# A change to a kernel

A Trainium2 kernel in raw Bass. Each change is traced through the code before it is run; then its result is given, and at the end why.

## The inputs

From the reference program:

~~~python
D_MODEL = 2048
BATCH = 1
SEQ = 256
DEPTH = 1
DEC_BATCH = 8
DEC_SEQ = 1
PAST_LEN = 2048
PAGE_SIZE = 128
D_CONV = D_MODEL // 2
CONV_W = 3
N_HEADS = 8
DK = D_MODEL // 32
DV = 2 * DK
QK_W = N_HEADS * 2 * DK
V_W = N_HEADS * DV
ROT_DIM = DK // 4
ROPE_THETA = 500000.0
N_MEM = 256
MEM_HEADS = 4
MEM_HD = D_MODEL // 8
CROSS_W = MEM_HEADS * MEM_HD
N_BRANCH = 3
N_KEYS = 128
N_EXPERTS = N_KEYS * N_KEYS
PEER_HEADS = 8
PEER_TOPK = 16
D_KEY = 256
Q_BLOCK = 128
PEER_BLOCK = 128
EPS = 1e-6
NEG_INF = -1e30
IN_WIDTHS = (D_CONV, D_CONV, D_CONV, QK_W, QK_W, V_W, CROSS_W, N_BRANCH * D_MODEL)
IN_COLS = sum(IN_WIDTHS)
SPLIT_POINTS = tuple(int(s) for s in np.cumsum(IN_WIDTHS)[:-1])
kernel_name = "hybrid_conv_diffattn_mem_peer_step"
~~~

The reference program's inputs, by name, type and shape:

~~~text
x_prompt: float32 [1, 256, 2048]
x_sample: float32 [8, 1, 2048]
mem_prompt: float32 [1, 256, 2048]
cache_k: float32 [1, 160, 128, 8, 128]
cache_v: float32 [1, 160, 128, 8, 128]
page_table: int32 [8, 16]
state_conv: float32 [1, 8, 2, 1024]
cache_mem_k: float32 [1, 8, 256, 4, 256]
cache_mem_v: float32 [1, 8, 256, 4, 256]
norm1_w: float32 [1, 2048]
w_in: float32 [1, 2048, 13312]
conv_w: float32 [1, 3, 1024]
q_norm_w: float32 [1, 64]
k_norm_w: float32 [1, 64]
lambda_q1: float32 [1, 64]
lambda_k1: float32 [1, 64]
lambda_q2: float32 [1, 64]
lambda_k2: float32 [1, 64]
subln_w: float32 [1, 128]
mem_norm_w: float32 [1, 2048]
w_mem_kv: float32 [1, 2048, 2048]
mq_norm_w: float32 [1, 256]
mk_norm_w: float32 [1, 256]
w_conv_out: float32 [1, 1024, 2048]
w_diff_out: float32 [1, 1024, 2048]
w_cross_out: float32 [1, 1024, 2048]
w_o: float32 [1, 2048, 2048]
norm2_w: float32 [1, 2048]
w_peer_q: float32 [1, 2048, 2048]
sub_keys: float32 [1, 2, 128, 128]
peer_u: float32 [1, 16384, 2048]
peer_v: float32 [1, 16384, 2048]
~~~

## The kernel

This version passes the check below. Parts that the changes do not touch are left out, as marked.

~~~python
from contextlib import ExitStack, contextmanager
import numpy as np
import concourse.bass as bass
from concourse import mybir
F32 = mybir.dt.float32
I32 = mybir.dt.int32
U32 = mybir.dt.uint32
ALU = mybir.AluOpType
ACT = mybir.ActivationFunctionType
X = mybir.AxisListType.X
ds = bass.ds
P = 128
D = 2048
KC = D // P
TP, TS = 256, 8
NT = TP + TS
DC = D // 2
BC = DC // P
HEADS, DK, DV = 8, 64, 128
# ... lines 20 to 22 left out
NKEY, PH, TOPK = 128, 8, 16
# ... lines 24 to 26 left out
BLK = 256
NR = 2
# ... lines 29 to 31 left out
        self.eng, self.sem, self.base, self.k = eng, sem, 0, 0
    def run(self, ins):
        ins.then_inc(self.sem, 1)
        self.k += 1
    def settle(self):
        self.eng.wait_ge(self.sem, self.base + self.k)
# ... lines 38 to 43 left out
    def loop(self, n, per):
        base, k = self.base, self.k
        with self.eng.Fori(0, n) as i:
            self.base, self.k = base + (i * per + k), 0
            yield i
            assert self.k == per, f"the body has {self.k} steps, not {per}"
        self.base, self.k = base, k + n * per
def build(nc, A, O):
# ... lines 52 to 62 left out
    peer_u, peer_v = A["peer_u"][0], A["peer_v"][0]
# ... lines 64 to 67 left out
    with ctx:
        def sb(name, shape, dt=F32):
            return ctx.enter_context(nc.sbuf_tensor("sb_" + name, shape, dt))
        def sem(name):
            return ctx.enter_context(nc.semaphore(name))
        ps = ctx.enter_context(nc.psum_tensor("ps", [P, 8, 512], F32))
        wring = sb("wring", [P, NR, KC, BLK])
        bregion = sb("bregion", [P, 4096])
# ... lines 76 to 79 left out
        mkv = sb("mkv", [P, 2, 2 * DC])
        S = sb("S", [P, TS, PAGES, 2 * HEADS])
# ... lines 82 to 87 left out
        oflat = oreg[:, :, :].rearrange("p a b -> p (a b)")
# ... lines 89 to 91 left out
        cflat = conv[:, :, :].rearrange("p a b -> p (a b)")
        PART = 8
        temp = [ring4[:, :, :].rearrange("p a b -> p (a b)"), bregion[:, :]]
        x_rows, h2_rows = rows[:, :, 0:D], rows[:, :, D:2 * D]
        cs_rows = Ad[:, :, :, :].rearrange("p a b c -> p (a b c)")
        n2_w, sk_rows = mkv[:, 0, :], mkv[:, 1, 0:2 * P].rearrange("p (c d) -> p c d", c=2)
        skT = mkv[:, 1, 2 * P:4 * P].rearrange("p (c d) -> p c d", c=2)
        sq_mkv = mkv[:, :, :].rearrange("p a b -> p (a b)")
        kpages = [ring4[:, n, :] for n in range(4)] + [sq_mkv[:, n * DC:(n + 1) * DC] for n in range(4)]
        ring_flat = ring4[:, :, :].rearrange("p a b -> p (a b)")
        scores = cflat[:, 0:3 * 2 * PH * NKEY].rearrange("p (t n) -> p t n", t=3)
        work = S[:, :, :, :].rearrange("p a b c -> p (a b c)")
        colrows, lam4 = work[0:72, 0:P], work[:, P:P + 4 * DK].rearrange("p (a n) -> p a n", a=4)
        mask = work[:, 0:2 * TP].rearrange("p (t n) -> p t n", t=2)
        sg = work[:, 1024:1024 + 2 * NT].rearrange("p (s n) -> p s n", s=2)
# ... lines 107 to 139 stand in the diff
        PV = 2 + PAGES - DP
        weighed = work[:, 0:DC]
        own_heads = [sq_mkv[0:n, o:o + DC] for n, o in ((MH, 2 * DC), (HEADS, 3 * DC))]
        ident = sb("ident", [P, P])
# ... lines 144 to 151 left out
        stat = sb("stat", [P, 64])
# ... lines 153 to 157 left out
        Ad_f, Sm_f = cs_rows, Sm[:, :, :, :].rearrange("p a b c -> p (a b c)")
        tmpm = small[:, 0:3, :].rearrange("p a b -> p (a b)")[:, 0:NT]
        names = """consts x_in x_clear mem_in cols_in st_in small_in lam_in rope_in pt_in x_ss x_scaled xT_full xT_taken
            cols_full cols_ready st_full chunk_full chunk_taken tr_full rows_taken kprod_ready
            scores_clear q_ready qk_stored q_scratch kpage_used token_done conv_ready cs_full cs_rows
            conv_stored sqrt_in sqrt_out mk_ready mkv_stored self_full self_in max_full max_diag mb_full
            exp_in exp_out sum_in sum_full a_ready attn_staged tt_full qk_T s_full sm_ready exp_ready
# ... lines 165 to 170 stand in the diff
        s = {n: sem(n) for n in names}
        w_landed = [sem(f"w_landed{i}") for i in range(NR)]
        bw_landed = [sem(f"bw_landed{i}") for i in range(NR)]
        k_landed = [sem(f"k_landed{i}") for i in range(8)]
# ... lines 175 to 185 stand in the diff
        def _(sp):
            sp.dma_start(colrows[0:16, :], A["norm1_w"][0].rearrange("(k p) -> k p", p=P)).then_inc(s["cols_in"], 16)
            sp.dma_start(colrows[16:32, :], A["mem_norm_w"][0].rearrange("(k p) -> k p", p=P)).then_inc(s["cols_in"], 16)
            sp.dma_start(colrows[32:56, :], A["conv_w"][0].rearrange("w (k p) -> (w k) p", p=P)).then_inc(s["cols_in"], 16)
            sp.dma_start(colrows[56:72, :], A["norm2_w"][0].rearrange("(k p) -> k p", p=P)).then_inc(s["cols_in"], 16)
            sp.dma_start(x_rows[:, 0:2, :], A["x_prompt"][0].rearrange("(t p) d -> p t d", p=P)).then_inc(s["x_in"], 16)
            sp.dma_start(x_rows[0:TS, 2, :], A["x_sample"].rearrange("b t d -> (b t) d")).then_inc(s["x_in"], 16)
            def fetch(r, src, col):
                sp.dma_start(wring[:, r], src[:, :, ds(col, BLK)]).then_inc(w_landed[r], 16)
            def stream(n, src, col, c0, before):
                for r in range(NR):
                    if before:
                        sp.wait_ge(s[before[0]], before[1] - 2 * (NR - 1 - r))
                    fetch(r, src, col + r * BLK)
                with sp.Fori(0, n // NR - 1) as i:
                    for r in range(NR):
                        sp.wait_ge(s["chunk_full"], i * (2 * NR) + (c0 + 2 * r + 2))
# ... lines 203 to 206 left out
            def gate_weights(b, n, r, i=0):
                sp.wait_ge(s["y_full"], i * (2 * NR) + (16 * b + 2 * n - 2))
                fetch(r, w_in, i * (NR * BLK) + (gate_col[b] + n * BLK))
            def branch_weights(b, n, r, i=0):
                sp.dma_start(bwring[:, r], w_br[b][:, :, ds(i * (NR * BLK) + n * BLK, BLK)]).then_inc(bw_landed[r], 16)
            for b in range(3):
                if b == 0:
                    for r in range(NR):
                        sp.wait_ge(s["chunk_full"], C_O - 2 * (NR - 1 - r))
                        fetch(r, w_in, gate_col[b] + r * BLK)
                    sp.wait_ge(s["chunk_full"], C_O)
# ... lines 218 to 224 left out
                    sp.wait_ge(s["attn_done"], 2)
# ... lines 226 to 230 left out
                else:
                    for r in range(NR):
                        gate_weights(b, r, r)
                        branch_weights(b, r, r)
                    with sp.Fori(0, 8 // NR - 1) as i:
                        for r in range(NR):
                            gate_weights(b, NR + r, r, i)
# ... lines 238 to 248 stand in the diff
            st = Steps(pool, s["pool_done"])
# ... lines 250 to 257 stand in the diff
            st_rows = ring4[0:2 * TS, 0, :]
            pool.dma_start(st_rows, A["state_conv"][0].rearrange("b t c -> (b t) c")).then_inc(s["st_in"], 16)
            for dst, name in ((qn_w, "q_norm_w"), (kn_w, "k_norm_w"), (mq_w, "mq_norm_w"), (mk_w, "mk_norm_w")):
                pool.dma_start(dst[:, :], A[name][0:1, :].to_broadcast([P, dst.shape[1]])).then_inc(s["small_in"], 16)
# ... lines 262 to 264 left out
            pool.dma_start(h2_rows[:, 0:2, :], A["mem_prompt"][0].rearrange("(t p) d -> p t d", p=P)).then_inc(s["mem_in"], 16)
            pool.dma_start(rope[:, :, :], rope_tab).then_inc(s["rope_in"], 16)
            st(nc.gpsimd.memset(ident[:, :], 0.0))
# ... lines 268 to 277 left out
            def load_pages(i, g):
                par, half = g // 4 % 2, g % 2
                if g % 4 == 0:
                    b = i * 2 + g // 4
                    pool.wait_ge(s["token_done"], i * 2 + (g // 4 + 1))
                    pool.dma_start(qb[:, par, :], q_dram[ds(b, 1), :].to_broadcast([P, DC])).then_inc(qb_landed[par], 16)
# ... lines 284 to 288 left out
            def multiply_pages(i, g):
                par, half = g // 4, g % 2
# ... lines 291 to 354 left out
            pool.dma_start(x_rows[:, 0:2, :], A["x_prompt"][0].rearrange("(t p) d -> p t d", p=P)).then_inc(s["x_again"], 16)
            pool.dma_start(x_rows[0:TS, 2, :], A["x_sample"].rearrange("b t d -> (b t) d")).then_inc(s["x_again"], 16)
            st(nc.gpsimd.iota(iota_i, pattern=[[1, TOPK]], base=0, channel_multiplier=0))
# ... lines 358 to 361 left out
            pool.dma_start(n2_w, A["norm2_w"][0:1, :].to_broadcast([P, D])).then_inc(s["n2_in"], 16)
            pool.dma_start(sk_rows, A["sub_keys"][0].rearrange("c k d -> k c d")).then_inc(s["sk_in"], 16)
            pool.wait_ge(s["h2_ready"], 1)
            pool.dma_start(h2_dram, h2_rows[0:TS, 2, :]).then_inc(s["h2_scratch"], 16)
# ... lines 366 to 407 stand in the diff
            mm = nc.tensor.matmul
            pe.wait_ge(s["consts"], 1)
            pe.wait_ge(s["cols_in"], 64)
            nc.tensor.transpose(ps[:, 0, 0:72], colrows, ident[0:72, 0:72]).then_inc(s["cols_full"], 1)
            pe.wait_ge(s["st_in"], 16)
            for j in range(BC):
                last = nc.tensor.transpose(ps[:, 1, j * 16:(j + 1) * 16], ring4[0:16, 0, j * P:(j + 1) * P], ident[0:16, 0:16])
            last.then_inc(s["st_full"], 1)
            def transpose_rows(src, k, bank, tiles):
                for t, (first, n) in enumerate(tiles):
                    last = nc.tensor.transpose(ps[:, bank, first:first + n], src[0:n, t, k * P:(k + 1) * P], ident[0:n, 0:n])
                return last
            pe.wait_ge(s["x_scaled"], 1)
            for k in range(KC):
                if k >= 4:
                    pe.wait_ge(s["xT_taken"], k - 3)
                transpose_rows(x_rows, k, 4 + k % 4, TILES).then_inc(s["xT_full"], 1)
            pe.wait_ge(s["xT_taken"], KC)
            def chunk(r, c, n, rhs):
                pe.wait_ge(s["chunk_taken"], n + 1)
                for k in range(KC):
                    last = mm(ps[:, (2 * r + c) % 4, 0:NT], wring[:, r, k, c * P:(c + 1) * P], rhs[:, k, :], start=(k == 0), stop=(k == KC - 1))
                last.then_inc(s["chunk_full"], 1)
            def linear(g0, n_blocks, c0, rhs, turn=None):
                with pe.Fori(0, n_blocks // NR) as i:
                    for r in range(NR):
                        pe.wait_ge(w_landed[r], i * 16 + 16 * (g0 // NR + 1))
# ... lines 435 to 441 left out
            def turner(c0, m0):
                def turn(q, m):
                    pe.wait_ge(s["chunk_taken"], m + (c0 + 4 + 1))
                    pe.wait_ge(s["rows_taken"], m + (m0 + 1))
                    for t, (first, n) in enumerate(TILES):
                        last = nc.tensor.transpose(ps[0:n, 4 + q % 2, t * P:(t + 1) * P], zst[:, q % 2, first:first + n], ident[:, :])
# ... lines 448 to 458 left out
            def conv_state():
                pe.wait_ge(s["conv_ready"], 1)
                pe.wait_ge(s["rows_taken"], 32 + 2)
                for j in range(BC):
                    last = nc.tensor.transpose(ps[0:2 + TS, 4 + j // 4, (j % 4) * P:(j % 4 + 1) * P], conv[:, BC + j, TP - 2:NT], ident[:, :])
# ... lines 464 to 522 left out
            def attention(n_heads, base, w):
# ... lines 524 to 526 left out
                with pe.Fori(0, n_heads // 2) as i:
# ... lines 528 to 536 left out
                    for u in range(2):
                        pe.wait_ge(s["qk_T"], i * 2 + (base + u + 1))
                        T = temp[u][:, 6 * w:6 * w + 1024]
# ... lines 540 to 588 left out
            def columns(i, k, kind):
# ... lines 590 to 592 left out
                for h in range(BC):
                    last = mm(ps[:, 3, ds(i * (4 * BC) + ((1 - kind) * 64 + k * BC + h), 1)], src[:, h * P:(h + 1) * P], ones[0:n, 0:1], start=True, stop=True)
# ... lines 595 to 630 left out
            for k in range(KC):
                if k >= 4:
                    pe.wait_ge(s["h2T_taken"], k - 3)
                transpose_rows(x_rows, k, 4 + k % 4, TILES).then_inc(s["h2T_full"], 1)
            pe.wait_ge(s["h2T_taken"], KC)
            pe.wait_ge(s["sk_in"], 16)
            for c in range(2):
                last = nc.tensor.transpose(ps[:, 6, c * P:(c + 1) * P], sk_rows[:, c, :], ident[:, :])
            last.then_inc(s["sk_full"], 1)
            pe.wait_ge(s["sk_ready"], 1)
            def score(q, m):
                pe.wait_ge(s["chunk_taken"], m + (C_PQ + 4 + 1))
                pe.wait_ge(s["rows_taken"], m + (R_PQ + 1))
                for t, (first, n) in enumerate(TILES):
                    last = mm(ps[0:n, 4 + q % 2, t * P:(t + 1) * P], zst[:, q % 2, first:first + n], skT[:, q % 2, :], start=True, stop=True)
                last.then_inc(s["tr_full"], 1)
            linear(G_PQ, 8, C_PQ, hT, score)
            pe.wait_ge(s["rows_taken"], 64 + 2)
            pe.wait_ge(s["chunk_taken"], 104 + 4)
            pe.wait_ge(s["zero_ready"], 1)
            def add_zero(t, start, stop):
                n = TILES[t][1]
                for q in range(4):
# ... lines 654 to 687 stand in the diff
            A_ = nc.scalar.activation
            act.sem_inc(s["chunk_taken"], 4)
            act.sem_inc(s["gate_done"], 2)
            junk = cflat[:, 0:D]
            def square_sums(tiles):
                for col, src, n in tiles:
                    st(A_(junk[0:n], src, ACT.Square, accum_out=stat[0:n, col:col + 1]))
            def root(n, ap):
                act.wait_ge(s["sqrt_in"], n)
                st(A_(ap, ap, ACT.Sqrt))
# ... lines 698 to 722 left out
            def to_rows(n_chunks, c0, m0, out, col):
                act.wait_ge(s["rows_taken"], m0 + 2)
                with st.loop(n_chunks // 4, 12) as i:
                    for q in range(4):
# ... lines 727 to 730 left out
                        at = ds(i * (4 * P) + (col + q * P), P)
                        st.run(A_(out[:, 0:2, at], ps[:, 4 + q % 2, 0:2 * P].rearrange("p (t n) -> p t n", t=2), ACT.Copy))
                        st(A_(out[0:TS, 2, at], ps[0:TS, 4 + q % 2, 2 * P:3 * P], ACT.Copy))
                        act.sem_inc(s["rows_taken"], 1)
# ... lines 735 to 778 left out
            def attention(n_heads, base, w, srcs, out, n_rows, scale):
                T0 = 6 * w
                tt = 512 * (w // P)
                with st.loop(n_heads // 2, 2 * (3 + 1 + n_rows + 1 + 1)) as i:
# ... lines 783 to 792 left out
                    for u in range(2):
                        act.wait_ge(s["sm_ready"], i * 2 + (base + u + 1))
                        for n in range(n_rows):
                            dst = temp[u][:, T0 + tt + n * 256:T0 + tt + (n + 1) * 256]
                            src = dst if n_rows == 4 else flat(u)[:, tt + n * 256:tt + (n + 1) * 256]
                            st.run(A_(dst, src, ACT.Exp, scale=scale, bias=stat[:, 16 * u + 4 + n:16 * u + 5 + n],
                                      accum_out=stat[:, 16 * u + 8 + n:16 * u + 9 + n]))
# ... lines 800 to 834 left out
            for k in range(KC):
                act.wait_ge(s["h2T_full"], k + 1)
                st(A_(hT[:, k, :], ps[:, 4 + k % 4, 0:NT], ACT.Copy, scale=cols[:, 56 + k:57 + k]))
                act.sem_inc(s["h2T_taken"], 1)
            act.wait_ge(s["x1_rows"], 1)
            square_sums([(t, x_rows[0:n, t, :], n) for t, (_, n) in enumerate(TILES)])
            act.sem_inc(s["n2_ss"], 1)
# ... lines 842 to 871 stand in the diff
            V = nc.vector
            TT, TSC, STT, CP, RED, REC = V.tensor_tensor, V.tensor_scalar, V.scalar_tensor_tensor, V.tensor_copy, V.tensor_reduce, V.reciprocal
            def signal(name, n=1):
                dve.sem_inc(s[name], n)
# ... lines 876 to 878 left out
            signal("rows_taken", 2)
# ... lines 880 to 913 left out
            def rows_from(n_chunks, m0, out, add=False):
                with st.loop(n_chunks // 4, 8) as i:
                    for q in range(4):
                        dve.wait_ge(s["tr_full"], i * 4 + (m0 + q + 1))
                        at = ds(i * (4 * P) + q * P, P)
                        src = ps[:, 4 + q % 2, 0:2 * P].rearrange("p (t n) -> p t n", t=2)
                        own = ps[0:TS, 4 + q % 2, 2 * P:3 * P]
# ... lines 921 to 1215 left out
            def merge(b, first, n):
                with st.loop(n // 4, 8) as i:
                    for q in range(4):
                        dve.wait_ge(s["gate_done"], i * 4 + (16 * b + first + q + 3))
                        dve.wait_ge(s["y_full"], i * 4 + (16 * b + first + q + 1))
                        at = ds(i * (4 * NT) + (BC + first + q) * NT, NT)
# ... lines 1222 to 1262 left out
            def best16(rows_of):
                for values, _, src, _ in rows_of:
                    st.run(V.max(values[:, 0:8], src))
                st.settle()
                for values, places, src, rest in rows_of:
                    st.run(V.max_index(places[:, 0:8], values[:, 0:8], src))
                    st.run(V.match_replace(rest, values[:, 0:8], src, -3e38))
                st.settle()
                for values, _, _, rest in rows_of:
                    st.run(V.max(values[:, 8:16], rest))
                st.settle()
# ... lines 1274 to 1384 stand in the diff
         ("conv_sample", (1, 8, 2, 1024))]
def rope_table():
    half = DK // 8
    freq = np.float32(500000.0) ** (-np.arange(half, dtype=np.float32) / np.float32(half))
# ... lines 1389 to 1391 left out
    return np.ascontiguousarray(tab.reshape(3, P, 2 * half).transpose(1, 0, 2))
def kernel(**inputs):
# ... lines 1394 to 1396 left out
    arrays, A, O = {}, {}, {}
    for name, a in list(inputs.items()) + [("rope_tab", rope_table())]:
        a = np.ascontiguousarray(a)
        arrays[f"in_{name}_dram"] = a
        A[name] = nc.dram_tensor(f"in_{name}_dram", a.shape, mybir.dt.from_np(a.dtype), kind="ExternalInput").ap()
    for name, shape in _OUTS:
        O[name] = nc.dram_tensor(f"out_{name}_dram", shape, F32, kind="ExternalOutput").ap()
# ... lines 1404 to 1406 left out
~~~

## The check

Each version is built for the chip and then run in the instruction-level simulator with its race detector on. The run must end, and the outputs must be finite and agree with the reference within bounds. A version can fail by a data race, a semaphore race, a deadlock, NaN or inf, wrong values, a read of memory that it has not written, or a refusal by the build. The simulator fills memory that was never written with NaN and refuses most reads of bytes that still belong to an earlier tile.

## Change 1, to the kernel above

~~~diff
--- before.py
+++ after.py
@@ -107,33 +107,33 @@
         rt = ring4[:, :, :].rearrange("p a b -> p (a b)")
         top_v, top_i = [mkv[:, 1, n:n + 3 * 256].rearrange("p (t n) -> p t n", t=3) for n in (4 * P, 4 * P + 3 * 256)]
         top_i = top_i.bitcast(U32)
-        top_f = rt[:, 0:256]
+        top_f, part_f, pick = rt[:, 0:32], rt[:, 32:64], rt[:, 64:96]
+        part_i = rt[:, 96:112].bitcast(U32)
+        shifted = rt[:, 112:240]
         win_v, win_p = [rt[:, n:n + 3 * P].rearrange("p (t n) -> p t n", t=3) for n in (256, 640)]
         win_p = win_p.bitcast(U32)
-        part_i, part_f = rt[:, 1024:1152].bitcast(U32), rt[:, 1152:1408]
-        pick = rt[:, 1408:1664]
         iota_i, iota_f = rt[:, 1664:1680].bitcast(I32), rt[:, 1680:1696]
         idx_f = rt[:, 1696:1824]
         idx_all = rt[:, 1824:2208].bitcast(I32).rearrange("p (t n) -> p t n", t=3)
         idx_flat = rt[:, 1824:2208].bitcast(I32)
         gates = rt[:, 2208:2592].rearrange("p (t n) -> p t n", t=3)
-        uidx = rt[:, 2824:2824 + 3 * TOPK].bitcast(I32).rearrange("p (s n) -> p s n", s=3)
+        uidx = rt[:, 2824:2824 + 4 * TOPK].bitcast(I32).rearrange("p (s n) -> p s n", s=4)
         sidx, sgate = rt[:, 2624:2632].bitcast(I32), rt[:, 2632:2640]
-        act_a = rt[:, 2640:2672].rearrange("p (s n) -> p s n", s=2)
-        act_g = rt[:, 2672:2704].rearrange("p (s n) -> p s n", s=2)
-        wexp = rt[:, 2704:2736].rearrange("p (s n) -> p s n", s=2)
+        act_a, act_g, wexp = [rt[:, n:n + 4 * TOPK].rearrange("p (s n) -> p s n", s=4) for n in (1024, 1088, 1152)]
+        own_a, own_g = rt[:, 1216:1224], rt[:, 1224:1232]
+        own_shifted, own_idx_f = rt[:, 1232:1360], rt[:, 1360:1488]
         wz = rt[:, 2736:2800].rearrange("p (b c) -> p b c", b=TS)
         denom = rt[:, 2800:2824]
         diag = rt[:, 3072:3584].rearrange("p (s n) -> p s n", s=4)
         zero512 = rt[:, 3584:4096]
-        hot = oflat[:, 2048:4096]
-        cand, cand_rest = [oflat[:, n:n + 3 * 256].rearrange("p (t n) -> p t n", t=3) for n in (0, 768)]
-        score_rest = work[:, 0:3 * NKEY].rearrange("p (t n) -> p t n", t=3)
-        shifted = oflat[:, 1536:1536 + 3 * P]
-        u_slots = [wring[:, r].rearrange("p k n -> p (k n)")[:, h * D:(h + 1) * D] for r in range(NR) for h in range(2)]
+        score_rest = cs_rows[:, 0:2 * NKEY].rearrange("p (c n) -> p c n", c=2)
+        cand, cand_rest, hot = [cs_rows[:, n:n + 256] for n in (256, 512, 768)]
+        UR, ER = 4, 8
+        w_slots = [wring[:, r].rearrange("p k n -> p (k n)")[:, h * D:(h + 1) * D] for r in range(NR) for h in range(2)]
         hflat = hT[:, :, :].rearrange("p k n -> p (k n)")
-        e_slots = [bregion[:, 0:D], bregion[:, D:2 * D], hflat[:, 0:D], hflat[:, D:2 * D]]
-        hb = [oflat[:, 0:D], oflat[:, D:2 * D]]
+        u_slots = [bregion[:, 0:D], bregion[:, D:2 * D], mkv[:, 0, :], work]
+        e_slots = w_slots + [hflat[:, 0:D], hflat[:, D:2 * D], oflat[:, 0:D], oflat[:, D:2 * D]]
+        hb = [cflat[:, 0:D], cflat[:, 2 * D:3 * D]]
         VR, DR = 4, 2
         v_slots = [rows[:, t, c * DC:(c + 1) * DC] for t in range(2) for c in range(3)]
         DP = 6
@@ -165,6 +165,7 @@
             p_ready at_full at_ready o_full attn_done vpage_used vo_ready sub_in sub_full sub_scaled
             gate_full gate_done y_full y_taken merge_ready x_again h2_ready h2T_full h2T_taken h2_scratch
             sk_in sk_full sk_ready gate_in gate_out idx_ready sT_full sT_in u_used a_in a_out w_ready
+            own_idx_ready own_gate_in own_gate_out own_a_in own_a_out own_w_ready
             diag_ready v_used yo_full y_ready y_stored hb_used zero_ready dve_done act_done pool_done
             n2_in lam_pre lam_exp x1_rows n2_ss sums_free weights_staged dpage_used weighed_ready
             weighed_used sums_masked columns_done sub_taken gather_turn loop_turn""".split()
@@ -175,11 +176,18 @@
         v_landed = [sem(f"v_landed{i}") for i in range(VR + DR)]
         qb_landed = [sem(f"qb_landed{i}") for i in range(2)]
         u_landed = [sem(f"u_landed{i}") for i in range(4)]
-        e_landed = [sem(f"e_landed{i}") for i in range(4)]
+        e_landed = [sem(f"e_landed{i}") for i in range(ER)]
         hb_landed = [sem(f"hb_landed{i}") for i in range(2)]
         G_QKV, G_CONV, G_MEM, G_GATE, G_O, G_PQ = 0, 16, 28, 36, 60, 68
         C_QKV, C_CONV, C_MEM, C_O, C_PQ = 0, 32, 56, 72, 88
         R_QKV, R_O, R_PQ = 0, 32, 48
+        SLOTS = 2 * PH * TOPK + TS
+        OWN, OWN_ROUTED = 14, 9
+        OWN0 = OWN * TOPK
+        def first_slot(g):
+            return g * TOPK + (TS if g >= OWN else 0)
+        def v_before(n):
+            return 0 if n < 2 * TOPK else (n - 2 * TOPK + 1) * (SLOTS - 20) // (SLOTS - 2 * TOPK)
         selfA = small[:, 4, 64:128].rearrange("p (h b) -> p h b", h=HEADS)
         block = ctx.enter_context(nc.Block())
         @block.sync
@@ -238,11 +246,12 @@
                             branch_weights(b, NR + r, r, i)
             stream(8, w_o, 0, C_O, ("y_full", 48))
             stream(8, w_pq, 0, C_PQ, ("chunk_full", C_PQ))
-            for t in range(2):
-                sp.wait_ge(s["y_ready"], t + 1)
-                sp.dma_start(O["y_prompt"][0, t * P:(t + 1) * P, :], x_rows[:, t, :]).then_inc(s["y_stored"], 16)
+            sp.wait_ge(s["y_ready"], 1)
+            sp.dma_start(O["y_prompt"][0, 0:P, :], x_rows[:, 0, :]).then_inc(s["y_stored"], 16)
+            sp.wait_ge(s["y_ready"], 2)
+            sp.dma_start(O["y_sample"].rearrange("b t d -> (b t) d"), x_rows[0:TS, 2, :]).then_inc(s["y_stored"], 16)
             sp.wait_ge(s["y_ready"], 3)
-            sp.dma_start(O["y_sample"].rearrange("b t d -> (b t) d"), x_rows[0:TS, 2, :]).then_inc(s["y_stored"], 16)
+            sp.dma_start(O["y_prompt"][0, P:2 * P, :], x_rows[:, 1, :]).then_inc(s["y_stored"], 16)
             sp.wait_ge(s["y_stored"], 48)
         @block.gpsimd
         def _(pool):
@@ -250,8 +259,8 @@
             pool.sem_inc(s["kpage_used"], 8)
             pool.sem_inc(s["vpage_used"], VR)
             pool.sem_inc(s["dpage_used"], DR)
-            pool.sem_inc(s["u_used"], 4)
-            pool.sem_inc(s["v_used"], 4)
+            pool.sem_inc(s["u_used"], UR)
+            pool.sem_inc(s["v_used"], ER)
             pool.sem_inc(s["hb_used"], 2)
             pool.sem_inc(s["token_done"], 2)
             pool.dma_start(pt[:, :], A["page_table"].rearrange("(a b) n -> a (b n)", a=1)).then_inc(s["pt_in"], 16)
@@ -366,42 +375,41 @@
             def gather(table, dst, idx, landed):
                 pool.sem_inc(s["gather_turn"], 1)
                 nc.gpsimd.indirect_dma_start(dst, None, table, bass.IndirectOffsetOnAxis(ap=idx, axis=0)).then_inc(landed, 16)
-            def gather_u(k, g, j):
-                pool.wait_ge(s["u_used"], g * TOPK + (j + 1))
-                gather(peer_u, u_slots[j % 4], uidx[:, k, j:j + 1], u_landed[j % 4])
-            def gather_v(k, g, j):
-                pool.wait_ge(s["v_used"], g * TOPK + (j + 1))
-                gather(peer_v, e_slots[j % 4], uidx[:, k, j:j + 1], e_landed[j % 4])
-            def heads(i, k):
-                st(nc.gpsimd.tensor_copy(uidx[:, (k + 1) % 3, :], idx_flat[:, ds(i * (3 * TOPK) + (k + 1) * TOPK, TOPK)]))
-                for j in range(TOPK):
-                    gather_u((k + 1) % 3, i * 3 + (k + 1), j)
-                    gather_v(k, i * 3 + k, j)
-            pool.wait_ge(s["idx_ready"], 1)
-            st(nc.gpsimd.tensor_copy(uidx[:, 0, :], idx_flat[:, 0:TOPK]))
-            for j in range(TOPK):
-                gather_u(0, 0, j)
-            pool.wait_ge(s["idx_ready"], 2)
-            with st.loop(2, 3) as i:
-                for k in range(3):
-                    heads(i, k)
-            pool.wait_ge(s["idx_ready"], 3)
-            with st.loop(3, 3) as i:
-                for k in range(3):
-                    heads(i + 2, k)
-            pool.wait_ge(s["idx_ready"], 4)
-            pool.wait_ge(s["h2_scratch"], 16)
-            for j in range(TOPK):
-                gather_v(0, 15, j)
-                if j % 2:
-                    b = j // 2
+            def gather_u(n, idx):
+                pool.wait_ge(s["u_used"], n + 1)
+                gather(peer_u, u_slots[n % UR], idx, u_landed[n % UR])
+            def gather_v(n, idx):
+                pool.wait_ge(s["v_used"], n + 1)
+                gather(peer_v, e_slots[n % ER], idx, e_landed[n % ER])
+            def expert_rows(n):
+                if OWN0 <= n < OWN0 + TS:
+                    return sidx[:, n - OWN0:n - OWN0 + 1]
+                m = n if n < OWN0 else n - TS
+                return uidx[:, m // TOPK % 4, m % TOPK:m % TOPK + 1]
+            v = 0
+            for n in range(SLOTS):
+                own = OWN0 <= n < OWN0 + TS
+                m = n if n < OWN0 else n - TS
+                if own:
+                    b = n - OWN0
+                    if b == 0:
+                        pool.wait_ge(s["own_idx_ready"], 1)
+                        pool.wait_ge(s["h2_scratch"], 16)
                     pool.wait_ge(s["hb_used"], b + 1)
                     pool.dma_start(hb[b % 2], h2_dram[b:b + 1, :].to_broadcast([P, D])).then_inc(hb_landed[b % 2], 16)
-                    pool.wait_ge(s["u_used"], 2 * P + b + 1)
-                    gather(peer_u, u_slots[b % 4], sidx[:, b:b + 1], u_landed[b % 4])
-            for b in range(TS):
-                pool.wait_ge(s["v_used"], 2 * P + b + 1)
-                gather(peer_v, e_slots[b % 4], sidx[:, b:b + 1], e_landed[b % 4])
+                elif m % TOPK == 0:
+                    g = m // TOPK
+                    pool.wait_ge(s["idx_ready"], g + 1)
+                    st(nc.gpsimd.tensor_copy(uidx[:, g % 4, :], idx_flat[:, g * TOPK:(g + 1) * TOPK]))
+                gather_u(n, expert_rows(n))
+                while v < v_before(n):
+                    if v == 0:
+                        pool.wait_ge(s["chunk_full"], C_PQ + 16)
+                    gather_v(v, expert_rows(v))
+                    v += 1
+            while v < SLOTS:
+                gather_v(v, expert_rows(v))
+                v += 1
             pool.wait_ge(s["qk_stored"], 64)
         @block.tensor
         def _(pe):
@@ -654,34 +662,33 @@
                     last = mm(ps[0:n, 4 * (t % 2) + q, :], zero512[:, 0:n], zero512, start=start, stop=stop, skip_group_check=True)
                 return last
             def add_heads(g0, n):
-                bank = 4 * (g0 // PH)
+                bank, v0 = 4 * (g0 // PH), first_slot(g0)
                 with pe.Fori(0, n) as g:
                     for j in range(TOPK):
                         pe.wait_ge(s["diag_ready"], g * TOPK + (g0 * TOPK + j + 1))
-                        pe.wait_ge(e_landed[j % 4], g * 64 + 16 * (g0 * 4 + j // 4 + 1))
+                        pe.wait_ge(e_landed[(v0 + j) % ER], g * (16 * TOPK // ER) + 16 * ((v0 + j) // ER + 1))
                         for q in range(4):
-                            last = mm(ps[:, bank + q, :], diag[:, j % 4, :], e_slots[j % 4][:, q * 512:(q + 1) * 512], start=False, stop=False, skip_group_check=True)
+                            last = mm(ps[:, bank + q, :], diag[:, j % 4, :], e_slots[(v0 + j) % ER][:, q * 512:(q + 1) * 512], start=False, stop=False, skip_group_check=True)
                         last.then_inc(s["v_used"], 1)
             add_zero(0, True, False)
-            add_heads(0, 7)
+            add_heads(0, PH)
+            add_zero(0, False, True).then_inc(s["yo_full"], 1)
+            add_zero(1, True, False)
+            add_heads(PH, 3)
             pe.wait_ge(s["sT_in"], 1)
-            nc.tensor.transpose(ps[:, 4, 0:TS], idx_f[0:TS, :], ident[0:TS, 0:TS])
-            nc.tensor.transpose(ps[:, 4, TS:2 * TS], gates[0:TS, 2, :], ident[0:TS, 0:TS]).then_inc(s["sT_full"], 1)
-            add_heads(7, 1)
-            add_zero(0, False, True).then_inc(s["yo_full"], 1)
-            pe.wait_ge(s["idx_ready"], 4)
-            add_zero(1, True, False)
-            add_heads(8, 8)
-            add_zero(1, False, True).then_inc(s["yo_full"], 1)
-            pe.wait_ge(s["y_ready"], 1)
+            nc.tensor.transpose(ps[:, 0, 0:TS], own_idx_f[0:TS, :], ident[0:TS, 0:TS])
+            nc.tensor.transpose(ps[:, 0, TS:2 * TS], gates[0:TS, 2, :], ident[0:TS, 0:TS]).then_inc(s["sT_full"], 1)
+            add_heads(PH + 3, OWN - PH - 3)
+            pe.wait_ge(s["own_w_ready"], 1)
             add_zero(2, True, False)
-            pe.wait_ge(s["w_ready"], 17)
             for b in range(TS):
-                pe.wait_ge(e_landed[b % 4], 16 * (64 + b // 4 + 1))
+                pe.wait_ge(e_landed[(OWN0 + b) % ER], 16 * ((OWN0 + b) // ER + 1))
                 for q in range(4):
-                    last = mm(ps[0:TS, q, :], wz[:, b, :], e_slots[b % 4][:, q * 512:(q + 1) * 512], start=False, stop=False, skip_group_check=True)
+                    last = mm(ps[0:TS, q, :], wz[:, b, :], e_slots[(OWN0 + b) % ER][:, q * 512:(q + 1) * 512], start=False, stop=False, skip_group_check=True)
                 last.then_inc(s["v_used"], 1)
             add_zero(2, False, True).then_inc(s["yo_full"], 1)
+            add_heads(OWN, 2 * PH - OWN)
+            add_zero(1, False, True).then_inc(s["yo_full"], 1)
         @block.scalar
         def _(act):
             st = Steps(act, s["act_done"])
@@ -842,30 +849,54 @@
             root(7, stat[:, 0:3])
             act.wait_ge(s["scores_clear"], 1)
             to_rows(16, C_PQ, R_PQ, scores, 0)
-            act.wait_ge(s["gate_in"], 1)
-            def winners(t):
-                st(A_(win_v[:, t, :], shifted[:, t * P:(t + 1) * P], ACT.Exp, scale=stat[:, t:t + 1]))
-            def diagonals(g0, n):
-                with st.loop(n, 1 + TOPK) as g:
-                    act.wait_ge(s["a_in"], g + (g0 + 1))
-                    st(A_(act_g[:, 0, :], act_a[:, 0, :], ACT.Gelu))
-                    act.sem_inc(s["a_out"], 1)
-                    act.wait_ge(s["w_ready"], g + (g0 + 1))
-                    for j in range(TOPK):
-                        act.wait_ge(s["v_used"], g * TOPK + (g0 * TOPK + j + 1))
-                        st(A_(diag[:, j % 4, :], ident[:, :], ACT.Copy, scale=wexp[:, 0, j:j + 1]))
-                        act.sem_inc(s["diag_ready"], 1)
+            def activations(g):
+                act.wait_ge(s["a_in"], g + 1)
+                st(A_(act_g[:, g % 4, :], act_a[:, g % 4, :], ACT.Gelu))
+                act.sem_inc(s["a_out"], 1)
+            def winners(g):
+                t, at = g // PH, slice(g % PH * TOPK, (g % PH + 1) * TOPK)
+                act.wait_ge(s["gate_in"], g + 1)
+                st(A_(win_v[:, t, at], shifted[:, at], ACT.Exp, scale=stat[:, t:t + 1]))
+                act.sem_inc(s["gate_out"], 1)
+            def own_winners():
+                act.wait_ge(s["own_gate_in"], 1)
+                st(A_(win_v[:, 2, :], own_shifted, ACT.Exp, scale=stat[:, 2:3]))
+                act.sem_inc(s["own_gate_out"], 1)
+            def own_activations():
+                act.wait_ge(s["own_a_in"], 1)
+                st(A_(own_g, own_a, ACT.Gelu))
+                act.sem_inc(s["own_a_out"], 1)
+            def diagonal(g, j):
+                k = g * TOPK + j
+                if j == 0:
+                    act.wait_ge(s["w_ready"], g + 1)
+                if k >= 4:
+                    g4, j4 = (k - 4) // TOPK, (k - 4) % TOPK
+                    act.wait_ge(s["v_used"], ER + first_slot(g4) + j4 + 1)
+                st(A_(diag[:, k % 4, :], ident[:, :], ACT.Copy, scale=wexp[:, g % 4, j:j + 1]))
+                act.sem_inc(s["diag_ready"], 1)
             winners(0)
-            winners(1)
-            act.sem_inc(s["gate_out"], 1)
-            diagonals(0, 4)
-            act.wait_ge(s["gate_in"], 2)
-            winners(2)
-            act.sem_inc(s["gate_out"], 1)
-            diagonals(4, 12)
-            act.wait_ge(s["a_in"], 2 * PH + 1)
-            st(A_(act_g[:, 0, 0:TS], act_a[:, 0, 0:TS], ACT.Gelu))
-            act.sem_inc(s["a_out"], 1)
+            v = 0
+            for n in range(SLOTS):
+                for k in range(v, v_before(n)):
+                    if not OWN0 <= k < OWN0 + TS:
+                        m = k if k < OWN0 else k - TS
+                        diagonal(m // TOPK, m % TOPK)
+                v = v_before(n)
+                m = n if n < OWN0 else n - TS
+                if n == OWN0 + TS - 1:
+                    own_activations()
+                elif not OWN0 <= n < OWN0 + TS and m % TOPK == TOPK - 1:
+                    g = m // TOPK
+                    activations(g)
+                    if g + 1 < 2 * PH:
+                        winners(g + 1)
+                    if g == OWN_ROUTED:
+                        own_winners()
+            for k in range(v, SLOTS):
+                m = k if k < OWN0 else k - TS
+                if not OWN0 <= k < OWN0 + TS:
+                    diagonal(m // TOPK, m % TOPK)
         @block.vector
         def _(dve):
             st = Steps(dve, s["dve_done"])
@@ -1274,111 +1305,113 @@
                 for values, places, _, rest in rows_of:
                     st.run(V.max_index(places[:, 8:16], values[:, 8:16], rest))
                 st.settle()
-            def half_best(t, m, area):
-                at, a = slice(m * NKEY, (m + 1) * NKEY), slice(m * TOPK, (m + 1) * TOPK)
-                return top_v[:, t, a], top_i[:, t, a], scores[:, t, at], score_rest[:, area, :]
-            def head_best(tiles, h):
+            def route(t, h):
+                if t == 0:
+                    dve.wait_ge(s["rows_taken"], R_PQ + 2 + 2 * h + 2)
+                else:
+                    dve.wait_ge(s["rows_taken"], R_PQ + 2 + 2 * PH)
+                halves = []
+                for c in range(2):
+                    m = 2 * h + c
+                    a = slice(m * TOPK, (m + 1) * TOPK)
+                    halves.append((top_v[:, t, a], top_i[:, t, a], scores[:, t, m * NKEY:(m + 1) * NKEY], score_rest[:, c, :]))
+                best16(halves)
                 a = 2 * h * TOPK
-                for t in tiles:
-                    v1, v2 = top_v[:, t, a:a + TOPK], top_v[:, t, a + TOPK:a + 2 * TOPK]
-                    st.run(TT(cand[:, t, :].rearrange("p (a b) -> p a b", a=TOPK), v1.unsqueeze(2).broadcast_to([P, TOPK, TOPK]),
-                              v2.unsqueeze(1).broadcast_to([P, TOPK, TOPK]), ALU.add))
-                st.settle()
-                a = slice(h * TOPK, (h + 1) * TOPK)
-                best16([(win_v[:, t, a], win_p[:, t, a], cand[:, t, :], cand_rest[:, t, :]) for t in tiles])
-            def experts(t, h0=0, nh=PH):
-                four, n = [P, nh, TOPK, TOPK], nh * TOPK
-                at = slice(h0 * TOPK, h0 * TOPK + n)
-                st(CP(top_f[:, 0:2 * n], top_i[:, t, 2 * h0 * TOPK:2 * h0 * TOPK + 2 * n]))
-                hf = top_f[:, 0:2 * n].rearrange("p (h c n) -> p h c n", h=nh, c=2)
-                hot_n = hot[:, 0:n * TOPK]
-                f4 = lambda ap: ap.rearrange("p (h a b) -> p h a b", h=nh, a=TOPK)
+                v1, v2 = top_v[:, t, a:a + TOPK], top_v[:, t, a + TOPK:a + 2 * TOPK]
+                st(TT(cand.rearrange("p (a b) -> p a b", a=TOPK), v1.unsqueeze(2).broadcast_to([P, TOPK, TOPK]),
+                      v2.unsqueeze(1).broadcast_to([P, TOPK, TOPK]), ALU.add))
+                at = slice(h * TOPK, (h + 1) * TOPK)
+                best16([(win_v[:, t, at], win_p[:, t, at], cand, cand_rest)])
+                square = [P, TOPK, TOPK]
+                hot3 = hot.rearrange("p (a b) -> p a b", a=TOPK)
+                st.run(CP(top_f, top_i[:, t, a:a + 2 * TOPK]))
                 for half, (op, arg) in enumerate(((ALU.logical_shift_right, 4), (ALU.bitwise_and, 15))):
-                    part = part_f[:, half * P:half * P + n]
-                    st(V.tensor_single_scalar(part_i[:, 0:n], win_p[:, t, at], arg, op))
-                    st(CP(part, part_i[:, 0:n]))
-                    pf = part.rearrange("p (h n) -> p h n", h=nh).unsqueeze(3).broadcast_to(four)
-                    st(TT(f4(hot_n), pf, iota_f.unsqueeze(1).unsqueeze(1).broadcast_to(four), ALU.is_equal))
-                    st(TT(f4(hot_n), f4(hot_n), hf[:, :, half, :].unsqueeze(2).broadcast_to(four), ALU.mult))
-                    st(RED(pick[:, half * P:half * P + n], hot_n.rearrange("p (a b) -> p a b", b=TOPK), X, ALU.add))
-                st(STT(idx_f[:, at], pick[:, 0:n], float(NKEY), pick[:, P:P + n], ALU.mult, ALU.add))
-                st(CP(idx_all[:, t, at], idx_f[:, at]))
-            for m in range(2 * PH):
-                dve.wait_ge(s["rows_taken"], R_PQ + 2 + m + 1)
-                if m == 2 * PH - 1:
-                    signal("idx_ready")
-                best16([half_best(t, m, t) for t in range(2)])
-                if m % 2:
-                    head_best((0, 1), m // 2)
-                if m == PH + 1:
-                    experts(0, 0, PH // 2)
-            def shift_winners(t0, n):
-                wv = win_v[:, t0:t0 + n, :].rearrange("p t (h n) -> p (t h) n", n=TOPK)
-                st(TT(shifted[:, t0 * P:(t0 + n) * P].rearrange("p (g n) -> p g n", n=TOPK), wv, wv[:, :, 0:1].broadcast_to([P, n * PH, TOPK]), ALU.subtract))
+                    part, found = [ap[:, half * TOPK:(half + 1) * TOPK] for ap in (part_f, pick)]
+                    st(V.tensor_single_scalar(part_i, win_p[:, t, at], arg, op))
+                    st(CP(part, part_i))
+                    st(TT(hot3, part.unsqueeze(2).broadcast_to(square), iota_f.unsqueeze(1).broadcast_to(square), ALU.is_equal))
+                    st(TT(hot3, hot3, top_f[:, half * TOPK:(half + 1) * TOPK].unsqueeze(1).broadcast_to(square), ALU.mult))
+                    st(RED(found, hot3, X, ALU.add))
+                numbers = (own_idx_f if t == 2 else idx_f)[:, at]
+                st(STT(numbers, pick[:, 0:TOPK], float(NKEY), pick[:, TOPK:2 * TOPK], ALU.mult, ALU.add))
+                st(CP(idx_all[:, t, at], numbers))
+            def route_next(g):
+                t, h = g // PH, g % PH
+                route(t, h)
+                signal("idx_ready")
+                at = slice(h * TOPK, (h + 1) * TOPK)
+                if t:
+                    dve.wait_ge(s["gate_out"], g - PH + 1)
+                st(TT(shifted[:, at], win_v[:, t, at], win_v[:, t, h * TOPK:h * TOPK + 1].broadcast_to([P, TOPK]), ALU.subtract))
                 signal("gate_in")
-            def softmax_gates(t0, n, n_out):
-                wv = win_v[:, t0:t0 + n, :].rearrange("p t (h n) -> p (t h) n", n=TOPK)
-                sums = denom[:, 0:n * PH]
-                dve.wait_ge(s["gate_out"], n_out)
+            def shift_own():
+                wv = win_v[:, 2, :].rearrange("p (h n) -> p h n", n=TOPK)
+                st(TT(own_shifted.rearrange("p (h n) -> p h n", n=TOPK), wv, wv[:, :, 0:1].broadcast_to([P, PH, TOPK]), ALU.subtract))
+                signal("own_gate_in")
+            def own_gates():
+                dve.wait_ge(s["own_gate_out"], 1)
+                wv = win_v[:, 2, :].rearrange("p (h n) -> p h n", n=TOPK)
+                sums = denom[:, 0:PH]
                 st(RED(sums, wv, X, ALU.add))
                 st(REC(sums, sums))
-                st(TT(gates[:, t0:t0 + n, :].rearrange("p t (h n) -> p (t h) n", n=TOPK), wv, sums.unsqueeze(2).broadcast_to([P, n * PH, TOPK]), ALU.mult))
-            shift_winners(0, 2)
-            experts(0, PH // 2, PH // 2)
-            signal("idx_ready")
-            softmax_gates(0, 2, 1)
-            def dot(h2, slot, out):
-                st(V.tensor_tensor_reduce(out=work, in0=u_slots[slot], in1=h2, scale=1.0, scalar=0.0, op0=ALU.mult, op1=ALU.add, accum_out=out))
+                st(TT(gates[:, 2, :].rearrange("p (h n) -> p h n", n=TOPK), wv, sums.unsqueeze(2).broadcast_to([P, PH, TOPK]), ALU.mult))
+                signal("sT_in")
+            def weigh(g):
+                t, at = g // PH, slice(g % PH * TOPK, (g % PH + 1) * TOPK)
+                dve.wait_ge(s["gate_out"], g + 1)
+                total = denom[:, 8:9]
+                st(RED(total, win_v[:, t, at], X, ALU.add))
+                st(REC(total, total))
+                dve.wait_ge(s["a_out"], g + 1)
+                if g >= 4:
+                    dve.wait_ge(s["diag_ready"], (g - 3) * TOPK)
+                st(STT(wexp[:, g % 4, :], win_v[:, t, at], total, act_g[:, g % 4, :], ALU.mult, ALU.mult))
+                signal("w_ready")
+            def dot(n, h2, out):
+                dve.wait_ge(u_landed[n % UR], 16 * (n // UR + 1))
+                st(V.tensor_tensor_reduce(out=u_slots[n % UR], in0=u_slots[n % UR], in1=h2, scale=1.0, scalar=0.0, op0=ALU.mult, op1=ALU.add, accum_out=out))
                 signal("u_used")
-            def dot_heads(g0, n):
-                t = g0 // PH
-                with st.loop(n, TOPK + 1) as g:
-                    for j in range(TOPK):
-                        dve.wait_ge(u_landed[j % 4], g * 64 + 16 * (g0 * 4 + j // 4 + 1))
-                        dot(h2_rows[:, t, :], j % 4, act_a[:, 0, j:j + 1])
-                    signal("a_in")
-                    dve.wait_ge(s["a_out"], g + (g0 + 1))
-                    dve.wait_ge(s["v_used"], g * TOPK + (g0 * TOPK + 4))
-                    st(TT(wexp[:, 0, :], act_g[:, 0, :], gates[:, t, ds(g * TOPK + g0 % PH * TOPK, TOPK)], ALU.mult))
-                    signal("w_ready")
-            def add_output(t):
+            def add_output(t, k):
                 n = TILES[t][1]
                 y = x_rows[0:n, t, :].rearrange("p (a b) -> p a b", a=4)
-                dve.wait_ge(s["yo_full"], t + 1)
+                dve.wait_ge(s["yo_full"], k)
                 st(TT(y, ps[0:n, 4 * (t % 2):4 * (t % 2) + 4, :], y, ALU.add))
                 signal("y_ready")
-            for g in range(PH // 2):
-                dot_heads(g, 1)
-                for h in (2 * g, 2 * g + 1):
-                    best16([half_best(2, 2 * h + c, c) for c in range(2)])
-                    head_best((2,), h)
-            shift_winners(2, 1)
-            dot_heads(4, 1)
-            experts(1)
-            signal("idx_ready")
-            dot_heads(5, 1)
-            experts(2)
-            softmax_gates(2, 1, 2)
-            signal("sT_in")
-            dot_heads(6, 2)
-            dve.wait_ge(s["sT_full"], 1)
-            st.run(CP(sidx, ps[:, 4, 0:TS]))
-            st(CP(sgate, ps[:, 4, TS:2 * TS]))
-            signal("idx_ready")
-            dot_heads(8, 1)
-            add_output(0)
-            dot_heads(9, 7)
-            for b in range(TS):
-                dve.wait_ge(hb_landed[b % 2], 16 * (b // 2 + 1))
-                dve.wait_ge(u_landed[b % 4], 16 * (64 + b // 4 + 1))
-                dot(hb[b % 2], b % 4, act_a[:, 0, b:b + 1])
-                signal("hb_used")
-            signal("a_in")
-            add_output(1)
-            dve.wait_ge(s["a_out"], 2 * PH + 1)
-            st(TT(wz.rearrange("p b c -> p (b c)")[:, 0:TS * TS:TS + 1], act_g[:, 0, 0:TS], sgate, ALU.mult))
-            signal("w_ready")
-            add_output(2)
+            route_next(0)
+            for g in range(2 * PH):
+                if g == OWN:
+                    for b in range(TS):
+                        dve.wait_ge(hb_landed[b % 2], 16 * (b // 2 + 1))
+                        dot(OWN0 + b, hb[b % 2], own_a[:, b:b + 1])
+                        signal("hb_used")
+                    signal("own_a_in")
+                for j in range(TOPK):
+                    dot(first_slot(g) + j, h2_rows[:, g // PH, :], act_a[:, g % 4, j:j + 1])
+                    if j == 3 and g + 1 < 2 * PH:
+                        route_next(g + 1)
+                    if j == 6 and g >= 1:
+                        weigh(g - 1)
+                    if j == 12 and 2 <= g < 2 + PH:
+                        route(2, g - 2)
+                        if g == 2 + PH - 1:
+                            shift_own()
+                    if j == 12 and g == 2 + PH:
+                        own_gates()
+                    if j == 9 and g == PH + 2:
+                        add_output(0, 1)
+                    if j == 14 and g == 12:
+                        dve.wait_ge(s["sT_full"], 1)
+                        st.run(CP(sidx, ps[:, 0, 0:TS]))
+                        st(CP(sgate, ps[:, 0, TS:2 * TS]))
+                        signal("own_idx_ready")
+                    if j == 9 and g == OWN:
+                        dve.wait_ge(s["own_a_out"], 1)
+                        st(TT(wz.rearrange("p b c -> p (b c)")[:, 0:TS * TS:TS + 1], own_g, sgate, ALU.mult))
+                        signal("own_w_ready")
+                signal("a_in")
+            weigh(2 * PH - 1)
+            add_output(2, 2)
+            add_output(1, 3)
 _OUTS = [("y_prompt", (1, 256, 2048)), ("y_sample", (8, 1, 2048)), ("k_prompt", (1, 1, 256, 8, 128)),
          ("v_prompt", (1, 1, 256, 8, 128)), ("conv_prompt", (1, 1, 2, 1024)), ("mem_k_prompt", (1, 1, 256, 4, 256)),
          ("mem_v_prompt", (1, 1, 256, 4, 256)), ("k_sample", (1, 8, 1, 8, 128)), ("v_sample", (1, 8, 1, 8, 128)),
~~~

### Trace

1. Hunks in diff order.
 - Layout: the small arrays in `rt` shrink or move. `score_rest`, `cand`, `cand_rest` and `hot` move to `cs_rows[0:1024]`. `u_slots` become two halves of `bregion`, `mkv[:,0,:]` and `work`. `e_slots` become 8: four in `wring`, two in `hflat`, two in `oflat`. `hb` moves to `cflat`.
 - Semaphores: the `own_*` names and `e_landed` x8 are added, with `SLOTS`, `OWN`, `first_slot` and `v_before`.
 - SP: the y stores become tile 0, sample, tile 1.
 - Pool: starting credits `UR`=4 and `ER`=8; the gathers are fully unrolled.
 - PE: own transposes go to bank 0, and the sample output precedes the end of tile 1.
 - ACT: diagonals are interleaved with Gelu and Exp.
 - DVE: routing per head; `dot` in place; `weigh`.

2. Do the pieces of `rt` overlap? In floats: top_f 0:32, part_f 32:64, pick 64:96, part_i 96:112, shifted 112:240, win_v 256:640, win_p 640:1024, act_a/act_g/wexp 1024:1216, own_a 1216:1224, own_g 1224:1232, own_shifted 1232:1360, own_idx_f 1360:1488, iota 1664:1696, idx_f to 1824, idx_all to 2208, gates to 2592, sidx/sgate 2624:2640, wz 2736:2800, denom 2800:2824 (`denom[:, 8:9]` inside), uidx 2824:2888, diag 3072:3584. All disjoint.

3. Larger regions. `work` is 8*16*16 = 2048 floats if PAGES is 16, one expert row. `mkv[:,0]` is 2048, while `top_v`/`top_i` and `skT` are in `mkv[:,1]`. `cs_rows` must hold 1024; the size of `Ad` is left out. `scores` is `cflat[0:6144]`: `hb[0]` covers tile 0 and `hb[1]` = 4096:6144 covers tile 2. Are those scores dead? Pool loads hb after `own_idx_ready`, given at g=12, j=14. route(0,·) ended at g=6 and route(2,·) at g=9. Tile 1, at 2048:4096, is untouched.

4. First gathers. gather_u(0) needs `idx_ready`>=1, which route_next(0) gives while scoring still runs. It writes `bregion`, whose branch weights PE consumed before `C_PQ`; DVE saw `rows_taken`, which follows PE's score, so the chain exists. `n2_w` must have been used earlier, before the dots need h2; its multiply is left out. The place of `zst` is left out too, so only printed aliases can be judged. gather_v(0) waits `chunk_full` C_PQ+16 = 104, the last chunk, so `wring` and `hT` are free. `oflat` no longer holds routing scratch.

5. Routing. Head h on tile 0 needs score columns m=2h and 2h+1, and the wait is 48+2+2h+2, exactly the second one. `hot3[a,b]` = (part[a]==iota[b])*top_f[b], reduced over b, gives the chosen key. Halves 0 and 1 match `win_p>>4` and `win_p&15`. Index = first*128+second. `idx_flat[g*16...]` reaches tile 1 at 128, as g=8 requires. ACT's `winners(g)` reads `shifted[:, at]`; its reuse at g>=8 waits `gate_out` g-7, i.e. that ACT read is done.

6. `dot` is in place, with `out` and `in0` one identical fp32 pattern. Its second input starts at partition 0 as well, so the Vector page's quadrant hazard has no case. `st` settles before `u_used`, and gather_u(n) needs `u_used` n+1 with 4 credits, i.e. dot n-4.

7. PE counts. v0 is 0, 128, 176, 232, all multiples of 8. Per group each of 8 semaphores rises 32, and `16*TOPK//ER` = 32. Slot 176, j=0: e_landed[0] >= 16*23; gathers 0,8,...,176 number 23. Slot 232: 30 gathers, wait 16*30. Own slot 224: 29. One gather per slot is in flight, since gather_v(n) waits matmul n-8. `diag_ready` counts routed slots only, and ACT's `k` does too; `first_slot(g4)+j4` converts back: k=224 gives k-4=220, g4=13, slot 208+12=220, wait 8+221. Right.

8. Rings of four. `uidx[g%4]` is overwritten at n=16g for g<14. At n=64, v_before(63)=32*244//232=33, so gather_v(32) has seen `v_used` 33, i.e. matmuls 0..24, and group 0's gathers have landed. wexp reuse waits `diag_ready` (g-3)*16. act_a[g%4] follows weigh(g-4), which saw `a_out`. act_g is rewritten only after `a_in` g+1, which comes after weigh(g-4).

9. Deadlock in the ordinary case. v_before: n=32 gives 1, n=263 gives 244. weigh(g) stands after dot 16g+22. The pool's gather_u there has passed gather_v up to at most n-20, needing matmul n-28, about 16g-7, which is in group g-1. That group's weigh came earlier. ACT's activations(g) at n=16g+15 follows diagonals of at most 16g-5, group g-1, whose weigh is at dot 16g+6. No cycle. winners(g+1) needs route_next(g+1) at j=3 of group g: earlier.

10. Does add_output(0,1) at dot 169 block? Slot 127's gather and diagonal appear at n=153 (122*244//232=128). ACT is then between activations(8) and (9), so `yo_full`=1 is reachable. own_gates at dot 172 needs `own_gate_out`, which ACT gives at n=159 after shift_own at g=9, j=12.

11. sT_full is awaited at dot 206. PE must finish slot 175 first: v_before(199)=168*244//232=176, so both pool and ACT reach it at n=199. ACT's next block is activations(12) at 207. w_ready 11 came in group 11. PE's `sT_in` was given at dot 172. Reachable. The bank 0 transpose follows `sT_in`, which follows DVE's read of banks 0-3 at j=9 of g=10; concurrent accumulation is in banks 4-7.

12. Tightest place: weigh(13), pushed to dot 238 by the own slots. Before gather_u(238) the pool has passed v_before(237)=206*244//232=216, so gather_v(215) needs matmul 207. 207 is the last of group 12, whose weight came in group 13. Slot 208 would have closed a cycle, but is not required. ACT issues diagonal 207 at n=229, before own_activations at 231. That call follows diagonals up to 209, needing w_ready 14 at dot 238; DVE awaits `own_a_out` only at dot 241. It holds.

13. Rest of the tail. gather_u(241): v<=218, matmul 210, w_ready 14 given. weigh(14) at dot 254: v_before(253)=233, gather_v(232) needs matmul 224, the first own one; `own_w_ready` came at 241. activations(15) at n=263 follows diagonals to slot 243, needing weigh(14): given. The final weigh(15) then gets `a_out` 16. PE's `add_zero(2, True, False)` comes after DVE's sidx/sgate read. `yo_full` order 0, 2, 1 matches add_output k=1,2,3 and SP's stores.

14. Own slots: hb_used b+1 with 2 credits; dots 224..231 raise it. wz's diagonal 0:64:9 has 8 elements, own_g times sgate with experts on partitions. Gates and indices for rows 0:8 come from tile 2. Correct.

15. Weighing: no printed line gives a race, a cycle or a wrong index. The riskiest new wait is gather_v's for still-used slots against the delayed weigh(13), a cycle avoided by `v_before` giving 216 at n=237. What remains is hidden aliasing of `zst` or `Ad` with early scratch. The forecast is a pass.

Verdict before the run: it passes the check (chance of passing: 82 in 100).

### Result

The version passed the check. It also gave the right result on a Trainium2 chip.

## Why change 1 passed

A near version failed with a data race:

~~~text
RaceCondition: Single-core race (core 0)
READ(sb_ring4) without proper synchronization with prior op WRITE(sb_ring4) which is DVE instruction #2082, but this READ is only synchronized with DVE instructions through #2054.
Prior Instruction I-15251 : DVE TensorScalarPtr wait:S[dve_done]>=1885 out=[dt.float32@sb_ring4_set+1776:[[4096, 128], [1, 16]]] in=[dt.float32@sb_ring4_set+64:[[4096, 128], [1, 16]], 128, dt.float32@sb_ring4_set+80:[[4096, 128], [1, 16]]] op0=AluOpType.mult reverse0=False op1=AluOpType.add reverse1=False apply_transpose=False is_tensor_scalar_addr=False is_scalar_tensor_tensor=True is_tensor_tensor_scan=False negate_second_output=False  update:S[dve_done]++1
[cut]
~~~

From that version to this one:

~~~diff
--- before.py
+++ after.py
@@ -122,5 +122,5 @@
         act_a, act_g, wexp = [rt[:, n:n + 4 * TOPK].rearrange("p (s n) -> p s n", s=4) for n in (1024, 1088, 1152)]
         own_a, own_g = rt[:, 1216:1224], rt[:, 1224:1232]
-        own_shifted = rt[:, 1232:1360]
+        own_shifted, own_idx_f = rt[:, 1232:1360], rt[:, 1360:1488]
         wz = rt[:, 2736:2800].rearrange("p (b c) -> p b c", b=TS)
         denom = rt[:, 2800:2824]
@@ -677,5 +677,5 @@
             add_heads(PH, 3)
             pe.wait_ge(s["sT_in"], 1)
-            nc.tensor.transpose(ps[:, 0, 0:TS], idx_f[0:TS, :], ident[0:TS, 0:TS])
+            nc.tensor.transpose(ps[:, 0, 0:TS], own_idx_f[0:TS, :], ident[0:TS, 0:TS])
             nc.tensor.transpose(ps[:, 0, TS:2 * TS], gates[0:TS, 2, :], ident[0:TS, 0:TS]).then_inc(s["sT_full"], 1)
             add_heads(PH + 3, OWN - PH - 3)
@@ -1333,6 +1333,7 @@
                     st(TT(hot3, hot3, top_f[:, half * TOPK:(half + 1) * TOPK].unsqueeze(1).broadcast_to(square), ALU.mult))
                     st(RED(found, hot3, X, ALU.add))
-                st(STT(idx_f[:, at], pick[:, 0:TOPK], float(NKEY), pick[:, TOPK:2 * TOPK], ALU.mult, ALU.add))
-                st(CP(idx_all[:, t, at], idx_f[:, at]))
+                numbers = (own_idx_f if t == 2 else idx_f)[:, at]
+                st(STT(numbers, pick[:, 0:TOPK], float(NKEY), pick[:, TOPK:2 * TOPK], ALU.mult, ALU.add))
+                st(CP(idx_all[:, t, at], numbers))
             def route_next(g):
                 t, h = g // PH, g % PH
~~~

The easiest break was tile 2's expert numbers. `route(2, g - 2)` writes head h during group h+2, while `route_next(g + 1)` starts tile 1 in group 7, long before PE transposes the numbers.

In the near version both tiles wrote `idx_f[:, at]`. The message names a DVE write at 1776 = 1696 + 80, head 5, with `pick` at 64 and 80 as inputs. The named write is #2082. It is likely `route_next(13)`, issued in group 12 after dot j=3. The reader is likely PE's `idx_f[0:TS, :]` transpose.

PE reached that transpose after slot 175. `gather_v(175)` follows `gather_u(199)`, which waits for `u_used` 200, hence dot 195, the j=3 dot. Counting `route` from that dot to its STT gives 28 steps, and 2054 + 28 = 2082.

Nothing orders PE's read before that write. Earlier tile 1 heads had also replaced tile 2's numbers, so the values would be wrong too (not run).

`numbers = (own_idx_f if t == 2 else idx_f)[:, at]` gives tile 2 its own 128 floats at 1360:1488, which only tile 2's routing writes. Its last write is in group 9, and `sT_in` comes in group 10. The deciding rule is the message's: a cross-engine read and write of the same bytes must be ordered.

The trace in hindsight. The forecast was right. The reasons are only partly those that decide it: step 2 shows `own_idx_f` disjoint and step 14 says "Gates and indices for rows 0:8 come from tile 2", but neither asks what tile 1's routing writes before PE's transpose. Step 11's own figure, `v_before(199)` = 176, is the one that places the near version's read beside `route_next(13)`. Steps 3 and 4 left the size of `Ad` and the place of `zst` open as left-out lines; the pass settles both for the simulator.

To carry over. When a batched routing pass is split per head and tiles are interleaved, check for each scratch array read later by another engine whether the next tile's routing writes the same columns before that read.
